# Re-timing of operand preparation, the Sqrt table load and a residual transpose in the last down projection (`WORK` and `finish`)

A Trainium2 kernel in Tile, reviewed for correctness before it was run.

## The reference

~~~python
import jax, jax.numpy as jnp
from jax import lax
import numpy as np
D_MODEL = 1024
BATCH = 1
SEQ = 512
DEPTH = 2
HEAD_DIM = 64
FOX_HEADS = 8
NSA_HEADS = 8
NSA_KV_HEADS = 2
NSA_GROUP = NSA_HEADS // NSA_KV_HEADS
CMP_BLOCK = 32
CMP_STRIDE = 16
CMP_HIDDEN = 4 * HEAD_DIM
SEL_BLOCK = 64
SEL_TOPK = 16
WINDOW = 512
Q_BLOCK = 128
ROPE_THETA = 500000.0
ROPE_DIM = HEAD_DIM // 4
D_FF = 4 * D_MODEL
RMS_EPS = 1e-6
FORGET_BIAS_INIT = 3.0
FORCE_SCORE = 1e6
NEG_BIG = -1e30
FOX_W = FOX_HEADS * HEAD_DIM
NSA_W = NSA_HEADS * HEAD_DIM
KV_W = NSA_KV_HEADS * HEAD_DIM
SPLITS = (FOX_W, FOX_W, FOX_W, FOX_HEADS, NSA_W, 6 * KV_W, 3 * NSA_HEADS, D_MODEL, D_MODEL)
D_IN = sum(SPLITS)
kernel_name = 'hybrid_fox_nsa_block'
def rmsnorm(x, g):
    xf = x.astype(jnp.float32)
    y = xf * lax.rsqrt(jnp.mean(xf * xf, axis=-1, keepdims=True) + RMS_EPS)
    return (y * g.astype(jnp.float32)).astype(x.dtype)
def partial_rope(t, pos):
    half = ROPE_DIM // 2
    inv = ROPE_THETA ** (-jnp.arange(half, dtype=jnp.float32) / half)
    ang = pos.astype(jnp.float32)[:, None] * inv[None, :]
    cos, sin = jnp.cos(ang), jnp.sin(ang)
    x1 = t[..., :half].astype(jnp.float32)
    x2 = t[..., half:ROPE_DIM].astype(jnp.float32)
    rot = jnp.concatenate([x1 * cos - x2 * sin, x2 * cos + x1 * sin], axis=-1)
    return jnp.concatenate([rot.astype(t.dtype), t[..., ROPE_DIM:]], axis=-1)
def to_heads(t, n):
    B, T, _ = t.shape
    return t.reshape(B, T, n, HEAD_DIM).transpose(0, 2, 1, 3)
def from_heads(o):
    B, H, T, dh = o.shape
    return o.transpose(0, 2, 1, 3).reshape(B, T, H * dh)
def n_cmp_blocks(T):
    return (T - CMP_BLOCK) // CMP_STRIDE + 1
def cmp_end_positions(T):
    return jnp.arange(n_cmp_blocks(T)) * CMP_STRIDE + CMP_BLOCK - 1
def cmp_to_sel_matrix(T):
    nc, n_sel = n_cmp_blocks(T), T // SEL_BLOCK
    cs = np.arange(nc) * CMP_STRIDE
    ce = cs + CMP_BLOCK
    ss = np.arange(n_sel) * SEL_BLOCK
    se = ss + SEL_BLOCK
    ov = np.clip(np.minimum(ce[:, None], se[None, :]) - np.maximum(cs[:, None], ss[None, :]), 0, None)
    return (ov / CMP_BLOCK).astype(np.float32)
def fox_attention(q, k, v, log_f):
    B, H, T, dh = q.shape
    c = jnp.cumsum(log_f, axis=-1)
    nb = T // Q_BLOCK
    qb = q.reshape(B, H, nb, Q_BLOCK, dh).transpose(2, 0, 1, 3, 4)
    cb = c.reshape(B, H, nb, Q_BLOCK).transpose(2, 0, 1, 3)
    kpos = jnp.arange(T)
    scale = HEAD_DIM ** -0.5
    def block(args):
        i, qi, ci = args
        qpos = i * Q_BLOCK + jnp.arange(Q_BLOCK)
        s = jnp.einsum('bhqd,bhkd->bhqk', qi, k, preferred_element_type=jnp.float32) * scale
        s = s + ci[..., :, None] - c[..., None, :]
        s = jnp.where(kpos[None, :] <= qpos[:, None], s, -jnp.inf)
        p = jax.nn.softmax(s, axis=-1)
        return jnp.einsum('bhqk,bhkd->bhqd', p.astype(v.dtype), v)
    out = lax.map(block, (jnp.arange(nb), qb, cb))
    return out.transpose(1, 2, 0, 3, 4).reshape(B, H, T, dh)
def compress_blocks(t, pos_emb, w1, b1, w2, b2):
    B, G, T, dh = t.shape
    nc = n_cmp_blocks(T)
    idx = np.arange(nc)[:, None] * CMP_STRIDE + np.arange(CMP_BLOCK)[None, :]
    blocks = t[:, :, idx, :] + pos_emb
    flat = blocks.reshape(B, G, nc, CMP_BLOCK * dh)
    return jax.nn.gelu(flat @ w1 + b1) @ w2 + b2
def nsa_attention(q, kc, vc, ks, vs, kw, vw):
    B, G, R, T, dh = q.shape
    n_sel = T // SEL_BLOCK
    top = min(SEL_TOPK, n_sel)
    nb = T // Q_BLOCK
    scale = HEAD_DIM ** -0.5
    cmp_end = cmp_end_positions(T)
    sel_map = jnp.asarray(cmp_to_sel_matrix(T))
    ks_blocks = ks.reshape(B, G, n_sel, SEL_BLOCK, dh)
    vs_blocks = vs.reshape(B, G, n_sel, SEL_BLOCK, dh)
    pad = ((0, 0), (0, 0), (WINDOW, 0), (0, 0))
    kw_pad = jnp.pad(kw, pad)
    vw_pad = jnp.pad(vw, pad)
    gather = jax.vmap(jax.vmap(lambda blocks, ix: blocks[ix]))
    qb = q.reshape(B, G, R, nb, Q_BLOCK, dh).transpose(3, 0, 1, 2, 4, 5)
    sel_ids = jnp.arange(n_sel)
    blk_start = sel_ids * SEL_BLOCK
    def block(args):
        i, qi = args
        q0 = i * Q_BLOCK
        qpos = q0 + jnp.arange(Q_BLOCK)
        s = jnp.einsum('bgrqd,bgnd->bgrqn', qi, kc, preferred_element_type=jnp.float32) * scale
        valid_c = cmp_end[None, :] <= qpos[:, None]
        p_c = jax.nn.softmax(jnp.where(valid_c, s, NEG_BIG), axis=-1) * valid_c
        o_c = jnp.einsum('bgrqn,bgnd->bgrqd', p_c.astype(vc.dtype), vc)
        imp = jnp.einsum('bgrqn,ns->bgqs', p_c, sel_map)
        future = blk_start[None, :] > qpos[:, None]
        forced = (sel_ids[None, :] == (qpos // SEL_BLOCK)[:, None]) | (sel_ids[None, :] == 0)
        imp = jnp.where(future, -1.0, jnp.where(forced, FORCE_SCORE, imp))
        _, idx = lax.top_k(imp, top)
        kg = gather(ks_blocks, idx).reshape(B, G, Q_BLOCK, top * SEL_BLOCK, dh)
        vg = gather(vs_blocks, idx).reshape(B, G, Q_BLOCK, top * SEL_BLOCK, dh)
        kpos = (idx[..., None] * SEL_BLOCK + jnp.arange(SEL_BLOCK)).reshape(B, G, Q_BLOCK, top * SEL_BLOCK)
        valid_s = kpos <= qpos[None, None, :, None]
        s = jnp.einsum('bgrqd,bgqkd->bgrqk', qi, kg, preferred_element_type=jnp.float32) * scale
        p_s = jax.nn.softmax(jnp.where(valid_s[:, :, None], s, -jnp.inf), axis=-1)
        o_s = jnp.einsum('bgrqk,bgqkd->bgrqd', p_s.astype(vg.dtype), vg)
        kwin = lax.dynamic_slice_in_dim(kw_pad, q0, WINDOW + Q_BLOCK, axis=2)
        vwin = lax.dynamic_slice_in_dim(vw_pad, q0, WINDOW + Q_BLOCK, axis=2)
        kpos_w = q0 - WINDOW + jnp.arange(WINDOW + Q_BLOCK)
        diff = qpos[:, None] - kpos_w[None, :]
        valid_w = (kpos_w[None, :] >= 0) & (diff >= 0) & (diff < WINDOW)
        s = jnp.einsum('bgrqd,bgkd->bgrqk', qi, kwin, preferred_element_type=jnp.float32) * scale
        p_w = jax.nn.softmax(jnp.where(valid_w, s, -jnp.inf), axis=-1)
        o_w = jnp.einsum('bgrqk,bgkd->bgrqd', p_w.astype(vwin.dtype), vwin)
        return o_c, o_s, o_w
    o_c, o_s, o_w = lax.map(block, (jnp.arange(nb), qb))
    unblock = lambda o: o.transpose(1, 2, 3, 0, 4, 5).reshape(B, G, R, T, dh)
    return unblock(o_c), unblock(o_s), unblock(o_w)
def hybrid_layer(x, norm_mix, w_in, b_forget, cmp_pos, cmp_w1, cmp_b1, cmp_w2, cmp_b2,
                 w_o_fox, w_o_nsa, w_out, norm_mlp, w_up, w_down):
    B, T, _ = x.shape
    h = rmsnorm(x, norm_mix)
    proj = h @ w_in
    q_a, k_a, v_a, f_a, q_b, kv_b, g_b, gate_a, gate_b = jnp.split(
        proj, np.cumsum(SPLITS)[:-1].tolist(), axis=-1)
    log_f = jax.nn.log_sigmoid((f_a + b_forget).astype(jnp.float32)).transpose(0, 2, 1)
    o_a = fox_attention(to_heads(q_a, FOX_HEADS), to_heads(k_a, FOX_HEADS), to_heads(v_a, FOX_HEADS), log_f)
    y_a = from_heads(o_a) @ w_o_fox
    pos = jnp.arange(T)
    q_n = partial_rope(to_heads(q_b, NSA_HEADS), pos).reshape(B, NSA_KV_HEADS, NSA_GROUP, T, HEAD_DIM)
    kc, vc, ks, vs, kw, vw = [to_heads(t, NSA_KV_HEADS) for t in jnp.split(kv_b, 6, axis=-1)]
    kc = compress_blocks(kc, cmp_pos[0], cmp_w1[0], cmp_b1[0], cmp_w2[0], cmp_b2[0])
    kc = partial_rope(kc, cmp_end_positions(T))
    vc = compress_blocks(vc, cmp_pos[1], cmp_w1[1], cmp_b1[1], cmp_w2[1], cmp_b2[1])
    ks = partial_rope(ks, pos)
    kw = partial_rope(kw, pos)
    o_c, o_s, o_w = nsa_attention(q_n, kc, vc, ks, vs, kw, vw)
    g = jax.nn.sigmoid(g_b).reshape(B, T, NSA_HEADS, 3).transpose(0, 2, 1, 3)
    g = g.reshape(B, NSA_KV_HEADS, NSA_GROUP, T, 3)
    o_n = g[..., 0:1] * o_c + g[..., 1:2] * o_s + g[..., 2:3] * o_w
    y_b = from_heads(o_n.reshape(B, NSA_HEADS, T, HEAD_DIM)) @ w_o_nsa
    mixed = jax.nn.sigmoid(gate_a) * y_a + jax.nn.sigmoid(gate_b) * y_b
    x = x + mixed @ w_out
    h = rmsnorm(x, norm_mlp)
    return x + jnp.square(jax.nn.relu(h @ w_up)) @ w_down
def setup_inputs(seed: int = 0) -> dict:
    key = jax.random.key(seed)
    ks = jax.random.split(key, 17)
    f32 = jnp.float32
    nrm = lambda k, shape, fan_in: jax.random.normal(k, shape, f32) * fan_in ** -0.5
    return {
        'x': jax.random.normal(ks[0], (BATCH, SEQ, D_MODEL), f32),
        'norm_mix': 1.0 + 0.02 * jax.random.normal(ks[1], (DEPTH, D_MODEL), f32),
        'w_in': nrm(ks[2], (DEPTH, D_MODEL, D_IN), D_MODEL),
        'b_forget': FORGET_BIAS_INIT + 0.1 * jax.random.normal(ks[3], (DEPTH, FOX_HEADS), f32),
        'cmp_pos': 0.02 * jax.random.normal(ks[4], (DEPTH, 2, CMP_BLOCK, HEAD_DIM), f32),
        'cmp_w1': nrm(ks[5], (DEPTH, 2, CMP_BLOCK * HEAD_DIM, CMP_HIDDEN), CMP_BLOCK * HEAD_DIM),
        'cmp_b1': 0.02 * jax.random.normal(ks[6], (DEPTH, 2, CMP_HIDDEN), f32),
        'cmp_w2': nrm(ks[7], (DEPTH, 2, CMP_HIDDEN, HEAD_DIM), CMP_HIDDEN),
        'cmp_b2': 0.02 * jax.random.normal(ks[8], (DEPTH, 2, HEAD_DIM), f32),
        'w_o_fox': nrm(ks[9], (DEPTH, FOX_W, D_MODEL), FOX_W),
        'w_o_nsa': nrm(ks[10], (DEPTH, NSA_W, D_MODEL), NSA_W),
        'w_out': nrm(ks[11], (DEPTH, D_MODEL, D_MODEL), D_MODEL),
        'norm_mlp': 1.0 + 0.02 * jax.random.normal(ks[12], (DEPTH, D_MODEL), f32),
        'w_up': nrm(ks[13], (DEPTH, D_MODEL, D_FF), D_MODEL),
        'w_down': 0.5 * nrm(ks[14], (DEPTH, D_FF, D_MODEL), D_FF),
        'norm_final': 1.0 + 0.02 * jax.random.normal(ks[15], (D_MODEL,), f32),
    }
def reference(x, norm_mix, w_in, b_forget, cmp_pos, cmp_w1, cmp_b1, cmp_w2, cmp_b2,
              w_o_fox, w_o_nsa, w_out, norm_mlp, w_up, w_down, norm_final):
    for l in range(DEPTH):
        x = hybrid_layer(x, norm_mix[l], w_in[l], b_forget[l], cmp_pos[l], cmp_w1[l], cmp_b1[l],
                         cmp_w2[l], cmp_b2[l], w_o_fox[l], w_o_nsa[l], w_out[l],
                         norm_mlp[l], w_up[l], w_down[l])
    return rmsnorm(x, norm_final)
_drawn_inputs = setup_inputs
def setup_inputs(seed=0):
    import zlib
    import numpy as np
    out = dict(_drawn_inputs(seed))
    spreads = {}
    factors = {'norm_mix': 6.233,
     'b_forget': 3.511,
     'cmp_pos': 8.0,
     'cmp_b1': 8.0,
     'cmp_b2': 7.141,
     'norm_mlp': 3.565,
     'norm_final': 2.855}
    for name, (base, spread) in spreads.items():
        noise = np.random.default_rng([zlib.crc32(name.encode()), seed]).standard_normal(out[name].shape)
        drawn = base * np.exp(spread * noise) if base else spread * noise
        out[name] = __import__('jax').numpy.asarray(drawn.astype(out[name].dtype))
    for name, factor in factors.items():
        out[name] = (out[name] * factor).astype(out[name].dtype)
    return out
~~~

## The kernel before

This version passed the check below.

Parts that the change does not touch are left out, as marked.

~~~python
from collections import deque
from contextlib import ExitStack
import numpy as np
import concourse.bacc as bacc
import concourse.bass as bass
import concourse.tile as tile
from concourse import mybir
from concourse.bass_utils import run_bass_kernel_spmd
F32 = mybir.dt.float32
F32R = mybir.dt.float32r
AF = mybir.ActivationFunctionType
OP = mybir.AluOpType
AX = mybir.AxisListType
L = 2
D = 1024
T = 512
KT = D // 128
NB = T // 128
HD = 64
NEG = -1e30
BIG = 3.0e38
SWAP = [8, 9, 10, 11, 12, 13, 14, 15, 0, 1, 2, 3, 4, 5, 6, 7] + list(range(16, 32))
C_QA, C_KA, C_VA, C_F, C_QB = 0, 512, 1024, 1536, 1544
C_KC, C_VC, C_KS, C_VS, C_KW, C_VW = (2056 + 128 * i for i in range(6))
C_G, C_GA, C_GB = 2824, 2848, 3872
COLS = dict(b1=4, b2k=1, pos_k=16, pos_v=16, w2k=256, w2v=128, bf=8, b2v=64)
OFF, N_SMALL = {}, 0
# ... lines 28 to 30 left out
CONST = dict(ident=128, tri=128, mask=512, cmask=128, rowv=4, ccmp=64, scmp=64)
COFF, N_CONST = {}, 0
# ... lines 33 to 66 left out
def layout(a):
# ... lines 68 to 70 left out
    for l in range(L):
# ... lines 72 to 104 left out
        s["b2k"] = np.tile(a["cmp_b2"][l, 0], 2)[:, None]
# ... lines 106 to 130 left out
class Body:
    def __init__(self, ctx, tc, nc, a):
        self.tc, self.nc, self.a = tc, nc, a
        P = lambda name, bufs, **kw: ctx.enter_context(tc.tile_pool(name=name, bufs=bufs, **kw))
# ... lines 135 to 138 left out
    BUFS = dict(raw=2, wh=2, wl=2, uh=8, ul=8, oh=8, ol=8, va=4, kd=2, q2=3, vn=1, e=2, t2=12, tmp=3,
                hl=1, r=1, crs=2, sx=3, small=1, cc=1, s4=6, big=1, kcz=1, g4=2)
    def t(self, tag, shape, dt=F32, name=None):
        return self.sb.tile(shape, dt, name=name or tag, tag=tag, bufs=self.BUFS[tag])
    def p(self, tag):
        return self.ps.tile([128, 512], F32, name="ps_" + tag, tag=tag, bufs=2)
# ... lines 145 to 191 left out
    LEAD = 1
# ... lines 193 to 222 left out
    def rstd(self, acc, tags=("O", "O"), wait=iter(()), exp=True, copy=True):
# ... lines 224 to 248 left out
        R = self.t("r", [128, T], name="R")[:, :128 * n]
# ... lines 250 to 326 left out
    def scores(self, u):
        nc = self.nc
        q, k = u["q"](), u["k"]()
        E = self.t("e", [128, 1280], name="E")
# ... lines 331 to 357 left out
    def transposes(self, u):
        nc = self.nc
        E = u["E"]
# ... lines 361 to 376 left out
    def values(self, u):
# ... lines 378 to 380 left out
        O = u["O"][0]
# ... lines 382 to 430 left out
    def compress(self, kc, vc, small, l):
        nc, a = self.nc, self.a
        A = []
# ... lines 434 to 484 left out
        G = self.t("tmp", [128, 4, 64], name="G")
        nc.vector.scalar_tensor_tensor(G, x3, 1.0, g, op0=OP.add, op1=OP.mult)
        G = G.rearrange("p (c i) n -> p c i n", c=2)
# ... lines 488 to 570 left out
    def setup(self):
        nc, a = self.nc, self.a
        self.ct = self.cp.tile([128, N_CONST], F32, name="ct")
# ... lines 574 to 577 left out
        self.CC = self.cp.tile([40, T], F32R, name="CC")
        nc.vector.memset(self.CC.bitcast(F32), 0.0)
        self.kcz = self.cp.tile([128, 2, 2, 224], F32R, name="kcz")
        nc.gpsimd.memset(self.kcz.bitcast(F32), 0.0)
        self.vz = self.cp.tile([128, 2, 2, 128], F32R, name="vz")
# ... lines 583 to 643 left out
    def layer(self, l, u):
# ... lines 645 to 662 left out
        VF = []
# ... lines 664 to 671 left out
        VN = self.t("vn", [128, NB, 4, 128], F32R)
# ... lines 673 to 731 left out
        MA = [self.t("va", [128, 2, T], name="ma") for _ in range(4)]
        ya = [st["oa", p] for p in range(4)]
        def nsa_units(h):
            p, e = divmod(h, 2)
            hk, r = divmod(h, 4)
            O = [None]
# ... lines 738 to 817 left out
    PLAIN = 8
    def mlp(self, l, x, u, acc, gm):
        nc, a = self.nc, self.a
        S = Pairs(self, l, x, gm)
# ... lines 822 to 828 left out
        R = None
# ... lines 830 to 840 left out
        for j in range(self.PLAIN):
# ... lines 842 to 849 left out
            if R is None:
                R, _ = self.rstd(acc, (self.turn_tag(), self.turn_tag()))
# ... lines 852 to 867 left out
        D = downs()
# ... lines 869 to 932 left out
    FOX_FILL = 1.8
    NSA_FILL = 0.95
    BUFS.update(tmp2=1)
    WARM = 10
# ... lines 937 to 945 left out
    def go(self):
        nc, a = self.nc, self.a
        self.gain = self.cp.tile([128, 40], F32, name="gain")
        nc.sync.dma_start(self.gain, a["gain"])
        self.ones2 = self.cp.tile([128, 2], F32, name="ones")
# ... lines 951 to 958 left out
        self.xs = [self.dp.tile([128, T], F32, name=f"xs{k}") for k in range(KT)]
# ... lines 960 to 967 left out
class Pairs:
# ... lines 969 to 990 left out
    def prepare(self, R):
# ... lines 992 to 1001 left out
        V = nc.vector
        for p in range(4):
# ... lines 1004 to 1017 left out
            A = nc.scalar
# ... lines 1019 to 1034 left out
    def pin(self, first):
        b, last = self.b, {}
        for i in self.nc.cur_bb.bb.instructions[first:]:
            if i.engine in last:
                b.tc.add_manual_dep(i, last[i.engine].name, mybir.DependencyInfo(
# ... lines 1040 to 1043 left out
    def combos(self, c, xs, p):
        b, nc = self.b, self.nc
        V, A = nc.vector, nc.scalar
# ... lines 1047 to 1072 left out
    JOB = ("t13", "t24", "hq", "h13", "ql", "hz", "h24", "l13", "l24", "lz")
# ... lines 1074 to 1103 left out
            a11, _, a21, a22 = self.blocks(k)
            s = self.sums.setdefault(k, {})
            o = s[i] = self.b.t("sx", [128, 512])[:, :128 * self.src[k][2]]
            x, y = (a21, a22) if i == 1 else (s[1], a11)
            self.nc.vector.tensor_tensor(o, x, y, op=OP.add)
    def source(self, k, i):
        a11, a12, _, a22 = self.blocks(k)
        s = self.sums.get(k, {})
        return (a11, s.get(1), s.get(2), a22, a11, a12, s.get(2))[i]
    def cast(self, k, i):
        ops = self.ops.setdefault(k, {})
        if k == len(self.src):
            self.part()
        elif k < len(self.src) and i not in ops:
            b = self.b
            n = 128 * self.src[k][2]
            h = b.t("uh", [128, 512], F32R, name="sh")[:, :n]
            lo = b.t("ul", [128, 512], F32R, name="sl")[:, :n]
            b.nc.scalar.copy(h, self.source(k, i))
            ops[i] = (h, lo)
    def rest(self, k, i):
        if k == len(self.src):
            self.remain()
        elif k < len(self.src) and (k, i) not in self.rested:
            self.rested.add((k, i))
            nc = self.nc
            h, lo = self.ops[k][i]
            src = self.source(k, i)
            nc.vector.tensor_tensor(lo, src, h.bitcast(F32), op=OP.subtract)
    def add(self, k, i):
        if k < len(self.src):
            nc = self.nc
            a11, a12, a21, _ = self.blocks(k)
            if i == 0 and self.src[k][2] < 4:
                nc.vector.tensor_tensor(a11, a11, a21, op=OP.add)
            elif i == 0:
                nc.gpsimd.dma_start(a11, a21, accum_op=OP.add)
            else:
                nc.gpsimd.dma_start(self.sums[k][2], a12, accum_op=OP.add)
    def convert(self, k):
        self.sum(k, 1)
        self.sum(k, 2)
        for i in (0, 1, 2, 5, 4, 3, 6):
            self.cast(k, i)
            yield
            self.rest(k, i)
            if i in (0, 2):
                self.add(k, i)
            yield
    def product(self, ps, k, i, xs, new):
        h, lo = self.ops[k][i]
        n = len(xs[i])
        def mm(w, x, **kw):
            self.nc.tensor.matmul(ps, w, x, skip_group_check=True, **kw)
        for p in range(n):
            c = slice(p * 128, (p + 1) * 128)
            xh, xl = xs[i][p]
            mm(h[:, c], xh, start=new and p == 0, stop=False)
            mm(h[:, c], xl, start=False, stop=False)
            mm(lo[:, c], xh, start=False, stop=p == n - 1)
    def after(self, name):
        f = self.post.pop(name, None)
        if f:
            f()
    def unit(self, xs, steps):
        b, nc = self.b, self.nc
        A = nc.scalar
        k = self.done
        self.done += 1
        n = k + 1
        cast, rest, after = self.cast, self.rest, self.after
        bank = lambda: b.bank()[:, :256]
        prev = lambda name: self.side(k - 1, name)
        def product(ps, i, new=False):
            self.product(ps, k, i, xs, new)
        yz = b.t("tmp2", [128, 2, 256], name="yz")
        y, z = yz[:, 0], yz[:, 1]
        a, q, d, r = bank(), bank(), bank(), bank()
        now, post = steps(a, q, d, r, y, z)
        product(a, 0, True)
        self.side(k - 2, "l24")
        cast(k, 4)
        self.sum(n, 1)
        after("relu21")
        cast(n, 0)
        rest(k, 4)
        after("relu11")
        product(d, 1, True)
        A.activation(q, a, AF.Copy, scale=-1.0)
        rest(k, 3)
        self.load(k + 2)
        if k == len(self.src) - self.EARLY[self.l]:
            b.plan.popleft()
            for _ in range(self.EARLY[self.l] - 1):
                b.fetch()
        after("relu2")
        rest(n, 0)
        cast(k, 6)
        product(q, 2)
        self.sum(n, 2)
        self.add(n, 0)
        if self.ends and n == len(self.src):
            self.bottom()
        after("sq")
        rest(k, 6)
        cast(n, 1)
        product(a, 5)
        prev("t13")
        A.activation(y, q, AF.Copy, scale=-1.0)
        cast(n, 2)
        prev("t24")
        prev("hq")
        self.side(k - 2, "lz")
        product(q, 4)
        now("o0")
        rest(n, 2)
        self.add(n, 2)
        A.copy(z, d)
        prev("h13")
        prev("ql")
        prev("hz")
        product(d, 6)
        prev("h24")
        rest(n, 1)
        A.copy(r, q)
        prev("l13")
        cast(n, 5)
        cast(n, 3)
        product(r, 3)
        now("out2")
        now("out1")
        after("o3")
        rest(n, 5)
        self.post = post
    post, EARLY = {}, (3, 2)
    def up(self, c4):
        V, A = self.nc.vector, self.nc.scalar
        c = c4()
        def steps(a, q, d, r, y, z):
            fs = dict(out2=lambda: V.tensor_tensor(c[:, 1, 256:], y, d, op=OP.subtract),
                      out1=lambda: V.tensor_tensor(c[:, 0, 256:], z, q, op=OP.add))
            post = dict(relu21=lambda: A.activation(c[:, 0, :256], r, AF.Relu),
                        relu11=lambda: A.activation(c[:, 1, :256], a, AF.Relu),
                        relu2=lambda: A.activation(c[:, :, 256:], c[:, :, 256:], AF.Relu),
                        sq=lambda: A.activation(c, c, AF.Square))
            return (lambda name: fs.get(name, int)()), post
        self.unit(self.xs, steps)
        return c
    def down(self, xs, jobs=()):
        V = self.nc.vector
        def add(x, ps, op=OP.add):
            V.tensor_tensor(x, x, ps, op=op)
        for m in range(4):
            x2, x1 = self.x[2 * m], self.x[2 * m + 1]
            def steps(a, q, d, r, y, z, x1=x1, x2=x2):
                l, h = slice(0, 256), slice(256, T)
                fs = dict(o0=lambda: add(x1[:, l], a),
                          out2=lambda: (add(x1[:, h], y), add(x1[:, h], d, OP.subtract)),
                          out1=lambda: (add(x2[:, h], z), add(x2[:, h], q)))
                return (lambda name: fs.get(name, int)()), dict(o3=lambda: add(x2[:, l], r))
            self.unit(xs, steps)
            if m < len(jobs):
                self.jobs[self.done - 1] = jobs[m]
    ENDS = ([(0, 0), (0, 1), (3, 0), (3, 1), (0, 2), (3, 2), (0, 3), (3, 3)]
            + [(i, p) for i in (1, 2) for p in range(4)] + [(5, 0)]
            + [(4, p) for p in range(4)] + [(5, p) for p in (1, 2, 3)] + [(6, p) for p in range(4)])
    def operand(self, i, p):
        if i in (0, 3):
            return self.tops[p][:, (i == 3) * 512:][:, :512]
        if i in (4, 5):
            return self.lows[p][:, (i == 5) * 512:][:, :512]
        return self.mid[:, p]
    def part(self):
        if self.ends:
            b, nc = self.b, self.nc
            j = len(self.entries)
            if j < 24:
                h = b.t("uh", [128, 512], F32R, name="sh")
                lo = b.t("ul", [128, 512], F32R, name="sl")
            else:
                both = b.t(("e", "raw")[j % 2], [128, 1024], F32R, name="ends")
                h, lo = both[:, :512], both[:, 512:]
            nc.scalar.copy(h, self.operand(*self.ENDS[j]))
            self.entries.append((h, lo))
    def remain(self):
        if self.ends:
            h, lo = self.entries[self.remained]
            src = self.operand(*self.ENDS[self.remained])
            self.remained += 1
            self.nc.vector.tensor_tensor(lo, src, h.bitcast(F32), op=OP.subtract)
    def bottom(self):
        b = self.b
        self.lows = []
        for _ in range(2):
            t = b.t("kd", [128, 2, 1024], name="raw")
            self.lows += [t[:, 0], t[:, 1]]
        for p in range(4):
            self.nc.sync.dma_start(self.lows[p], b.a["wde"][p, 1])
    WORK = dict(enumerate((
        "relu21 -l24 relu11 relu2 r c", "sq -lz r t13 hq", "t24 ql h24 c", "l24 r h13 c", "l13 r hz m", "lz c m",
        "r c m", "r c s m", "r c s c", "r s r c f", "s r f c", "r f c c", "r f c r", "c r r", "c r", "c r",
        "c r c r c r", "c r c r", "c r c r")))
    def finish(self, xs):
        b, nc = self.b, self.nc
        V, A = nc.vector, nc.scalar
        n = len(self.src)
        two = lambda: (b.bank(), b.bank())
        At, Qt = two(), two()
        self.mid = b.t("vn", [128, 4, 512], name="mid")
        o = [b.t("va", [128, 1024], name="o") for _ in range(4)]
        gain = b.t("hl", [128, 1024], name="gain")
        nc.sync.dma_start(gain, b.a["gain_row"])
        few = b.t("sx", [128, 512], name="few")
        few = [few[:, 4 * i:4 * i + 4] for i in range(8)]
        l, h, whole = slice(0, 512), slice(512, 1024), slice(0, 512)
        def turn(banks, half, first, new=True):
            for i in range(2):
                for j in range(4):
                    tok = slice(half * 256 + i * 128, half * 256 + i * 128 + 128)
                    nc.tensor.matmul(banks[i][:, j * 128:(j + 1) * 128], self.x[first + j][:, tok], b.ident,
                                     is_transpose=True, start=new and j == 0, stop=False, skip_group_check=True)
        def product(j, banks, new=False, only=(0, 1), cols=whole):
            i, p = self.ENDS[j]
            wh, wl = (w[:, cols] for w in self.entries[j])
            xh, xl = xs[i][p]
            for t in only:
                s = slice(t * 128, t * 128 + 128)
                for f, (a, m) in enumerate(((xh, wh), (xh, wl), (xl, wh))):
                    nc.tensor.matmul(banks[t][:, cols], a[:, s], m, start=new and f == 0, stop=f == 2,
                                     skip_group_check=True)
        def square(t, cols, i):
            s = b.t("tmp", [128, T], name="sq")[:, :cols.stop - cols.start]
            A.activation(s, o[t][:, cols], AF.Square, accum_out=few[i][:, t:t + 1])
        def plus(t, cols, ps, op=OP.add):
            V.tensor_tensor(o[t][:, cols], o[t][:, cols], ps, op=op)
        def more(t, i, root=True):
            ts = slice(t, t + 1)
            v, s = few[3][:, ts], few[4][:, ts]
            V.scalar_tensor_tensor(v, few[i][:, ts], 1.0 / D, v, op0=OP.mult, op1=OP.add)
            if root:
                A.activation(s, v, AF.Sqrt)
        def scaled(t):
            V.tensor_tensor(o[t][:, h], o[t][:, h], gain[:, h], op=OP.mult)
        def row(t):
            v, s, r, q, rc = (few[i][:, t:t + 1] for i in (3, 4, 5, 6, 7))
            V.reciprocal(r, s)
            V.tensor_mul(q, r, r)
            V.scalar_tensor_tensor(q, q, -0.5, v, op0=OP.mult, op1=OP.mult)
            V.scalar_tensor_tensor(rc, q, 1.5, r, op0=OP.add, op1=OP.mult)
        def store(t, cols, before=False):
            x, rc = o[t][:, cols], few[7][:, t:t + 1]
            if before:
                A.activation(x, x, AF.Copy, scale=rc)
            else:
                V.scalar_tensor_tensor(x, x, rc, gain[:, cols], op0=OP.mult, op1=OP.mult)
            nc.sync.dma_start(b.a["y"][t, :, cols], x)
        mids = {name: iter(range(4)) for name in "msf"}
        def work(name):
            if name in "cr":
                if len(self.entries if name == "c" else range(self.remained)) < len(self.ENDS):
                    (self.part if name == "c" else self.remain)()
            elif name in mids:
                p = next(mids[name])
                mid, low, top = self.mid[:, p], self.operand(4, p), self.operand(0, p)
                if name == "m":
                    V.tensor_tensor(mid, low, self.operand(3, p), op=OP.add)
                    nc.gpsimd.dma_start(low, top, accum_op=OP.add)
                elif name == "s":
                    V.tensor_tensor(mid, mid, top, op=OP.add)
                else:
                    nc.gpsimd.dma_start(mid, self.operand(5, p), accum_op=OP.add)
            elif name in self.post:
                self.after(name)
            else:
                self.side(n - 2 if name[0] == "-" else n - 1, name.strip("-"))
        def ahead(j):
            for name in self.WORK.get(j, "").split():
                work(name)
        turn(Qt, 0, 4)
        for j in range(8):
            product(j, At if self.ENDS[j][0] == 0 else Qt, j == 0)
            ahead(j)
            if j == 0:
                Dt, Et = two(), two()
            if j == 5:
                b.table(AF.Sqrt, b.ident)
        for t in range(2):
            A.copy(o[t][:, h], Qt[t])
            A.activation(Qt[t], At[t], AF.Copy, scale=-1.0)
        turn(Et, 0, 0)
        for j in range(8, 12):
            product(j, Dt, j == 8)
            if j == 8:
                for t in range(2):
                    A.copy(o[t][:, l], At[t])
            ahead(j)
        for t in range(2):
            A.copy(At[t], Dt[t])
        for j in range(12, 16):
            product(j, Qt)
            if j == 13:
                turn(At, 1, 4, False)
            if j < 15:
                ahead(j)
            if j == 13:
                for t in range(2):
                    A.copy(o[2 + t][:, h], At[t])
        for t in range(2):
            A.activation(At[t], Qt[t], AF.Copy, scale=-1.0)
        ahead(15)
        product(16, Et)
        ahead(16)
        def products(js, banks, i, cols=whole, new=False):
            for j in js:
                product(j, banks, new and j == js[0], (i,), cols)
        def higher(t):
            plus(t, h, Qt[t % 2])
            square(t, h, 0)
        def start(ts):
            V.tensor_scalar(few[3][:, ts], few[0][:, ts], 1.0 / D, 1e-6, op0=OP.mult, op1=OP.add)
        fours, fives, sixes = range(17, 21), range(21, 24), range(24, 28)
        products(fours[:1], Qt, 0)
        turn(At, 1, 0, False)
        products(fours[1:], Qt, 0)
        for t in range(2):
            A.copy(o[2 + t][:, l], At[t])
        ahead(17)
        products(fours, Qt, 1)
        higher(2)
        higher(0)
        ahead(18)
        products(fives, Et, 0)
        scaled(0)
        higher(1)
        higher(3)
        scaled(3)
        products(fives, Et, 1)
        plus(0, l, Et[0])
        square(0, l, 1)
        start(slice(0, 4))
        scaled(1)
        more(0, 1)
        products(sixes, Dt, 0)
        scaled(2)
        plus(1, l, Et[1])
        square(1, l, 1)
        row(0)
        store(0, h, True)
        store(0, l)
        first, second = slice(0, 256), slice(256, 512)
        products(sixes, Dt, 1, first)
        more(1, 1)
        plus(2, l, Dt[0], OP.subtract)
        square(2, l, 1)
        row(1)
        store(1, h, True)
        store(1, l)
        products(sixes, At, 1, second, True)
        more(2, 1)
        plus(3, l, Dt[1], OP.subtract)
        square(3, first, 1)
        row(2)
        plus(3, second, At[1][:, second], OP.subtract)
        square(3, second, 2)
        store(2, h, True)
        more(3, 1, False)
        more(3, 2)
        store(2, l)
        row(3)
        store(3, h, True)
        store(3, l)
def chain(*gens):
    for g in gens:
        yield from g
def beside(a, b):
    for _ in b:
        next(a, None)
        yield
    yield from a
def alternate(a, b):
    live = [a, b]
    while live:
        for g in list(live):
            try:
                next(g)
            except StopIteration:
                live.remove(g)
            else:
                yield
def build(arrays):
    nc = bacc.Bacc("TRN2", target_bir_lowering=False, num_devices=1, dynamic_dma_scratch_size=4096)
    a = {k: nc.dram_tensor(k, v.shape, mybir.dt.from_np(v.dtype), kind="ExternalInput").ap()
         for k, v in arrays.items()}
    a["y"] = nc.dram_tensor("y", (NB, 128, D), F32, kind="ExternalOutput").ap()
    with tile.TileContext(nc) as tc, ExitStack() as ctx:
        Body(ctx, tc, nc, a).go()
    return nc
def kernel(**inputs):
    arrays = layout({k: np.asarray(v) for k, v in inputs.items()})
    nc = build(arrays)
    r = run_bass_kernel_spmd(nc, [arrays], core_ids=[0])
    return np.ascontiguousarray(np.asarray(r.results[0]["y"])).reshape(1, T, D)
~~~

## The change

The last down projection interleaves its 28 weight-operand products with the ACT casts ("c") and DVE remainders ("r") that split each operand into high and low parts. The change moves the late casts and remainders forward, so that the tail after product 17 is free for squares, row statistics and stores. The Sqrt table load and the transpose of the second token half into `At` also move one product earlier, to fill ACT and PE gaps.

~~~diff
--- before.py
+++ after.py
@@ -1300,10 +1300,10 @@
         for p in range(4):
             self.nc.sync.dma_start(self.lows[p], b.a["wde"][p, 1])
     WORK = dict(enumerate((
         "relu21 -l24 relu11 relu2 r c", "sq -lz r t13 hq", "t24 ql h24 c", "l24 r h13 c", "l13 r hz m", "lz c m",
-        "r c m", "r c s m", "r c s c", "r s r c f", "s r f c", "r f c c", "r f c r", "c r r", "c r", "c r",
-        "c r c r c r", "c r c r", "c r c r")))
+        "r c m", "r c s m", "r c s c", "r s r c f", "s r f c", "r f c c", "r f c r", "c c r r", "c r c r", "c r",
+        "c r c r c r c r", "c r", "")))
     def finish(self, xs):
         b, nc = self.b, self.nc
         V, A = nc.vector, nc.scalar
         n = len(self.src)
@@ -1384,9 +1384,9 @@
             product(j, At if self.ENDS[j][0] == 0 else Qt, j == 0)
             ahead(j)
             if j == 0:
                 Dt, Et = two(), two()
-            if j == 5:
+            if j == 4:
                 b.table(AF.Sqrt, b.ident)
         for t in range(2):
             A.copy(o[t][:, h], Qt[t])
             A.activation(Qt[t], At[t], AF.Copy, scale=-1.0)
@@ -1400,9 +1400,9 @@
         for t in range(2):
             A.copy(At[t], Dt[t])
         for j in range(12, 16):
             product(j, Qt)
-            if j == 13:
+            if j == 12:
                 turn(At, 1, 4, False)
             if j < 15:
                 ahead(j)
             if j == 13:
~~~

## The check

The check is the build for the chip, then a run in the instruction-level simulator with its race detector on. The run must end, and the outputs must be finite and agree with the reference within bounds. The ways it can end:

A. it passes
B. a data race: two accesses to the same memory (SBUF, PSUM or DRAM) that nothing orders, a PSUM bank conflict among them
C. a semaphore race: a wait that different increments can meet, or an increment or clear that is not ordered with a wait and can change what the wait sees
D. deadlock or hang: instructions wait on each other for ever, whether the build finds the cycle, the simulator stops, or the run times out
E. NaN or inf turns up in an output or on the way
F. wrong values: finite, but they differ from the reference by more than the check allows
G. a read of memory that was never written or still holds another tile's data, or an access out of bounds
H. the build refuses the kernel: no space, an operand or instruction that the hardware rules do not allow, or a check of the builder such as low-precision accumulation
I. the chip stops the program with an error

## The review, before the run

**Counts of casts and remainders (highest risk).** Each `part()` appends one `(h, lo)` pair and writes only `h`. Each `remain()` writes the `lo` of the next pair. All 28 entries of `ENDS` are multiplied with both halves: `((xh, wh), (xh, wl), (xl, wh))`.

- Before `finish`, the last `unit` runs `cast(n, ·)` for 0, 1, 2, 5, 3, which is 5 casts. It runs `rest(n, ·)` for 0, 2, 1, 5, which is 4 remainders.
- Slots 0 to 12 of `WORK` are unchanged and hold 13 "c" and 13 "r". That gives 18 casts and 17 remainders after `ahead(12)`.
- The old tail had 1+1+1+3+2+2 = 10 "c" and 2+1+1+3+2+2 = 11 "r". It reached exactly 28 and 28.
- The new tail is `"c c r r"`, `"c r c r"`, `"c r"`, `"c r c r c r c r"`, `"c r"`, `""`. It has 2+2+1+4+1+0 = 10 "c" and also 2+2+1+4+1+0 = 10 "r". It ends at 28 casts and 27 remainders.

The old `"c r r"` caught up the remainder that trailed by one. The new tail pairs every "r" with a "c", so the lag of one is never recovered. The guard in `work` only suppresses surplus words; it does not drain what is missing. No visible code after `ahead(18)` calls `remain()`.

The initial counts of 5 and 4 come from visible lines. A fifth early remainder with five casts would make the "r" in `ahead(0)` index past `entries`, so the passing version supports them.

**What the missing remainder touches.** Entry 27 is `(6, 3)`. Since 27 ≥ 24 and odd, it is `both = b.t("raw", [128, 1024])`, with `h = both[:, :512]` and `lo = both[:, 512:]`. `nc.scalar.copy(h, ...)` writes the first half and nothing writes the second. `products(sixes, Dt, 0)` reaches `product(27, ...)`, whose f=1 matmul reads `wl`, all 512 columns of that half. The "raw" tag has two slots already used by earlier tiles, so those bytes still belong to another tile. The simulator should refuse the read.

**Index order.** In the new tail a remainder never overtakes its cast: 20/19 after slot 13, 22/21 after 14, 23/22 after 15, 27/26 after 16, 28/27 after 17. There is no IndexError while tracing.

**Slots of "uh" and "ul" (8 each).** Entry j ≥ 8 needs product j−8 finished.
- Entry 19 at `ahead(13)` needs product 11.
- Entries 20 and 21 at `ahead(14)` need 12 and 13.
- Entry 22 at `ahead(15)` needs 14, and entry 23 at `ahead(16)` needs 15.

All of these precede in code order, so no cycle appears.

**Slots of "e" and "raw" (2 each).** Entries 24 and 26 take "e"; 25 and 27 take "raw". The visible reads of `tops` end with the last "s" in slot 10, so the earlier allocation at `ahead(16)` looks safe.

**`mid` contents.** The "m", "s" and "f" words are unmoved. Entries 24 to 27 are cast after every "f", and Tile orders the accumulating DMA before the cast.

**Transpose moved to `j == 12`.** `A.copy(At[t], Dt[t])` precedes it and the evacuation into `o[2 + t][:, h]` stays at `j == 13`. Nothing visible uses `At` between them. The written bits of `At` come from the earlier products, as before.

**Table load at `j == 4`.** Relu and Square from `self.post` run in slots 0 and 1. The visible ACT work after it is Copy, Square and Sqrt. It affects timing only.

**Numerics.** The arithmetic is otherwise the same.

The place that deserves least trust is the tail of `WORK`: it is one "r" short, and product 27 consumes the missing `lo`.

Chances: A 4%, B 1%, C 0.5%, D 3%, E 6%, F 2%, G 81%, H 2%, I 0.5%.

Forecast: G

## The result

The version read memory that it had not written, or went out of bounds.

~~~text
RuntimeError: Attempt to read data for sbuf tensor ends_16717 (id: 2820) accessed memory that's potentially conflicting with
  - raw_16306 (line 142, 
~~~

## The repair

A later version passed the same check. Against the failing version:

~~~diff
--- before.py
+++ after.py
@@ -1295,19 +1295,19 @@
         b = self.b
         self.lows = []
         for _ in range(2):
             t = b.t("kd", [128, 2, 1024], name="raw")
             self.lows += [t[:, 0], t[:, 1]]
         for p in range(4):
             self.nc.sync.dma_start(self.lows[p], b.a["wde"][p, 1])
     WORK = dict(enumerate((
         "relu21 -l24 relu11 relu2 r c", "sq -lz r t13 hq", "t24 ql h24 c", "l24 r h13 c", "l13 r hz m", "lz c m",
-        "r c m", "r c s m", "r c s c", "r s r c f", "s r f c", "r f c c", "r f c r", "c c r r", "c r c r", "c r",
+        "r c m", "r c s m", "r c s c", "r s r c f", "s r f c", "r f c c", "r f c r", "c c r r", "c r c r r", "c r",
         "c r c r c r c r", "c r", "")))
     def finish(self, xs):
         b, nc = self.b, self.nc
         V, A = nc.vector, nc.scalar
         n = len(self.src)
         two = lambda: (b.bank(), b.bank())
         At, Qt = two(), two()
         self.mid = b.t("vn", [128, 4, 512], name="mid")
         o = [b.t("va", [128, 1024], name="o") for _ in range(4)]
~~~

## Why

**The fault.** The rewritten tail of `WORK` holds one "r" too few. `part()` creates an entry and writes only its high half: `nc.scalar.copy(h, self.operand(*self.ENDS[j]))`. The low half exists only after the matching `remain()`, so the number of "r" words must bring `remained` up to 28.

The counts run as follows.

| Stage | casts | remainders |
|---|---|---|
| last `unit`: `cast(n, ·)` for 0, 1, 2, 5, 3; `rest(n, ·)` for 0, 2, 1, 5 | 5 | 4 |
| `WORK` slots 0 to 12, unchanged | 13 | 13 |
| old slots 13 to 18 | 10 | 11 |
| new slots 13 to 18 | 10 | 10 |
| total, old | 28 | 28 |
| total, new | 28 | 27 |

The remainder that trails by one at the start was recovered by the second "r" of the old `"c r r"`. The new slots pair each "r" with a "c", so the lag lasts to the end. The test in `work` against `len(self.ENDS)` stops surplus words and does not notice a shortfall.

**From the shortfall to the message.** Only the last entry is left without a remainder, entry 27, `(6, 3)`. Because 27 is not below 24 and is odd, its tile is `b.t(("e", "raw")[j % 2], [128, 1024], F32R, name="ends")` under the tag "raw". The copy writes columns 0 to 511 and gives the tile its slot. Columns 512 to 1023 keep the bytes of the tile that held the slot before.

`products(sixes, Dt, 0)` then reaches product 27, where `(xh, wl)` reads those columns. The message names a tile `ends_16717` in conflict with `raw_16306`, allocated at line 142, the `return` of `t()`. A tile's name need not be its tag (`bottom` names "kd" tiles "raw"), but the "raw" tag fits: among the `ends` tiles only the odd entries 25 and 27 use its slots, and the count leaves only 27 incomplete.

**The repair.** Slot 14 changes from `"c r c r"` to `"c r c r r"`. After slot 13 there are 20 casts and 19 remainders. Slot 14 now ends at 22 and 22, slot 15 at 23 and 23, slot 16 at 27 and 27, and slot 17 at 28 and 28. No remainder runs ahead of its cast, and entry 27's `lo` is written in slot 17, before any product of the sixes.

This is a cure: the missing subtraction is performed again, and the check is not silenced. It is the only line that differs from the failing version.

The other parts of the change had nothing to do with the fault. The Sqrt table load at `j == 4`, the transpose at `j == 12` and the earlier casts all stay in the version that passed.

**Not settled.** The message is cut off and names neither the instruction nor the byte range. That the reader is the f=1 matmul of product 27 follows from the count and from the order of the code.

## On a chip

By the code, product 27 would multiply `xh` by leftover bytes of an earlier "raw" tile instead of the small remainder of the weights. Through `Dt` and `At[1]` this would enter `o[2]` and `o[3]`, and through the row statistics all of those rows, giving wrong outputs. This rests on the code alone; no chip run is shown.

## The review in hindsight

The review was right on the letter and the place. What decided it was counting both words over the whole of `WORK`, with the starting state included: 5 casts against 4 remainders from the last `unit`, then "It ends at 28 casts and 27 remainders."

The starting lag mattered. Setting the old tail beside the new one shows one "r" fewer, but without the lag the eleventh "r" could pass for a surplus that the guard drops. In the new tail each slot has as many "r" as "c", so a reader who looked at it alone and assumed an even start would have found nothing missing. The review also confirmed the 5 and 4 by noting that an even start would make the first "r" of slot 0 index past `entries` in the version that had passed.

Following entry 27 to the "raw" tag then pointed to a stale read, and the message does name another tile, `raw_16306`, as the conflict. No real flaw shows in the result.

## What to carry to other kernels

When a hand-written schedule of producer steps is reshuffled, add up each kind of step from its starting state to its end and compare the totals with what the consumers read. A slot that looks unbalanced may be paying off a lag carried in from earlier code. A guard that ignores surplus steps does not detect missing ones. Where one tile holds two halves written by different steps, a missing step leaves a half that may still belong to the slot's earlier tile, and the simulator can then refuse its read, as it did here.
